# A change to a kernel

A Trainium2 kernel in raw Bass. Each change is traced through the code before it is run; then its result is given, and at the end why.

## The inputs

From the reference program:

~~~python
D_MODEL = 1024
BATCH = 1
SEQ = 512
DEPTH = 2
DN_HEADS = 4
DN_DK = 128
DN_DV = 128
DN_CONV = 4
DN_CHUNK = 64
DN_WIDTH = DN_HEADS * DN_DV
POOL_WINDOWS = (2, 4, 8, 16)
POOL_GROUP = 128
POOL_WIDTH = POOL_GROUP * len(POOL_WINDOWS)
SA_HEADS = 4
SA_HEAD_DIM = 128
SA_WIDTH = SA_HEADS * SA_HEAD_DIM
IDX_HEADS = 4
IDX_DIM = 64
TOPK_MAX = 256
Q_BLOCK = 128
ROPE_THETA = 10000.0
NORM_EPS = 1e-6
N_BRANCH = 3
BRANCH_WIDTH = 512
SPLIT_SIZES = (DN_WIDTH, DN_WIDTH, DN_WIDTH, DN_WIDTH, DN_HEADS, DN_HEADS,
               POOL_WIDTH, POOL_WIDTH,
               SA_WIDTH, SA_WIDTH, SA_WIDTH, SA_WIDTH, IDX_HEADS * IDX_DIM, IDX_DIM, IDX_HEADS,
               N_BRANCH * D_MODEL)
IN_WIDTH = sum(SPLIT_SIZES)
DEPTH_2 = 1
N_HEADS = 8
N_KV = 2
HEAD_DIM = 64
HPG = N_HEADS // N_KV
NSA_WIDTH = N_HEADS * HEAD_DIM
KV_WIDTH = N_KV * HEAD_DIM
ROPE_DIM = HEAD_DIM // 4
ROPE_THETA_2 = 500000.0
CMP_BLOCK = 32
CMP_STRIDE = 16
SLC_BLOCK = 64
N_SLC = 16
WINDOW = 512
def setup_inputs(seed=0):
    out = dict(first_inputs(seed))
    for name, value in second_inputs(seed + 1).items():
        if name != "x":
            out[name + "_2"] = value
    return out
def setup_inputs(seed=0):
    import zlib
    import numpy as np
    out = dict(_drawn_inputs(seed))
    spreads = {}
    factors = {'gate_b': 8.0,
     'dn_onorm': 5.524,
     'q_norm': 8.0,
     'k_norm': 8.0,
     'norm1_w_2': 8.0,
     'q_norm_w_2': 8.0,
     'k_norm_w_2': 21.816,
     'phi_k_pos_2': 64.0,
     'phi_v_pos_2': 194.68,
     'conv_b_2': 11.097,
     'lru_ba_2': 64.0,
     'lru_bx_2': 47.536,
     'norm2_w_2': 19.763}
    for name, (base, spread) in spreads.items():
        noise = np.random.default_rng([zlib.crc32(name.encode()), seed]).standard_normal(out[name].shape)
        drawn = base * np.exp(spread * noise) if base else spread * noise
        out[name] = jnp.asarray(drawn.astype(out[name].dtype))
    for name, factor in factors.items():
        out[name] = (out[name] * factor).astype(out[name].dtype)
    return out
~~~

## The kernel

This version passes the check below. Parts that the changes do not touch are left out, as marked.

~~~python
import math
from contextlib import ExitStack
import numpy as np
import concourse.bass as bass
from concourse import mybir
F32 = mybir.dt.float32
F32R = mybir.dt.float32r
ACT = mybir.ActivationFunctionType
ALU = mybir.AluOpType
AXX = mybir.AxisListType.X
T = 512
D = 1024
# ... lines 13 to 72 left out
    for n, key in enumerate(keys):
# ... lines 74 to 115 left out
        self.at, self.parts, self.n = {}, [], 0
    def add(self, name, a):
        a = np.asarray(a, np.float32)
        a = a.reshape(128, -1)
        self.at[name] = (self.n, self.n + a.shape[1])
        self.parts.append(a)
        self.n += a.shape[1]
    def array(self):
        return np.ascontiguousarray(np.concatenate(self.parts, axis=1))
def rope_np(seq, dim, theta):
    inv = theta ** (-np.arange(0, dim, 2, dtype=np.float32) / np.float32(dim))
    ang = np.arange(seq, dtype=np.float32)[:, None] * inv[None, :].astype(np.float32)
    return np.cos(ang).astype(np.float32), np.sin(ang).astype(np.float32)
def constants():
    c = Packed()
    i = np.arange(128)
    c.add("ident", np.eye(128))
    c.add("ones", np.ones((128, 128)))
    c.add("mean", np.full((128, 128), 1.0 / 128.0))
    c.add("first", np.broadcast_to(i[:, None] % 32 == 0, (128, 128)))
    c.add("blk", (i[:, None] // 64 == i[None, :] // 64))
    c.add("decay", np.where(i[:, None] <= i[None, :], 0.0, NEG))
    reset = np.ones((128, T))
    reset[:, ::128] = 0.0
    c.add("reset", reset)
    cnt = np.zeros((4, 16), np.float32)
    for g, w in enumerate((2, 4, 8, 16)):
        cnt[g] = np.float32(1.0) / np.minimum(np.arange(1, 17), w).astype(np.float32)
    c.add("count", np.broadcast_to(cnt[None], (128, 4, 16)))
    c.add("eps", np.full((128, 1), EPS))
# ... lines 146 to 175 left out
    at, n = {}, 0
# ... lines 177 to 184 left out
        at[name] = (n, n + k)
        n += k
    return at, n
def pack_columns(I):
    at, n = column_names()
# ... lines 190 to 210 left out
    swapped = np.concatenate([np.arange(8, 16), np.arange(8), np.arange(16, 64)])
# ... lines 212 to 217 left out
    put("lam", chunks(I["lru_lambda_2"][0]))
# ... lines 219 to 222 left out
    def then_inc(self, sem, n=1):
        return self
NOTHING = Nothing()
SHARED = {
    "pe_heads": "dn_mm tp gl h_g h_kk dn_up on_up h_w h_kv h_r h_uw sc_w sc_s sc_o on_mm",
    "pe_rows": "norm_mm qk_mean q2_mm k2_mm pl_mm lru_mm",
    "pe_attend": "sel_mm sp_s sp_t sp_o ns_s ns_t ns_o cm_s cm_t",
    "pe_compress": "ph_mm c_tr c_out ck_mm",
# ... lines 231 to 243 stand in the diff
    "dve_sums": "acc acc2 f_sq",
# ... lines 245 to 248 left out
        self.nc, self.stack, self.counting = nc, stack, True
# ... lines 250 to 262 left out
    def sig(self, name, *key, by=1):
        s = self.sem(name)
        if not name.startswith("free"):
            of = SEM_OF.get(name, name)
            self.n[of] = self.n.get(of, 0) + by
            if self.counting:
                assert (name, key) not in self.value, (name, key)
                self.value[(name, key)] = self.n[of]
        if self.counting:
            assert (name, key) not in self.used, (name, key)
            self.used.add((name, key))
        assert (name, key) in self.value, (name, key)
        return s, by
    def dma(self, name, *key):
        return self.sig(name, *key, by=16)
    def at(self, name, *key):
        return (None, 0) if self.counting else (self.sem(name), self.value[(name, key)])
# ... lines 280 to 287 left out
    def wait_ge(self, sem, value):
        if self.e is not None and self.passed.get(sem.name, 0) < value:
            self.passed[sem.name] = value
            self.e.wait_ge(sem, value)
    def dma(self, out, in_):
        return NOTHING if self.e is None else self.e.dma_start(out, in_)
class Vec(Lane):
    def tt(self, out, a, b, op):
        return NOTHING if self.e is None else self.e.tensor_tensor(out, a, b, op)
    def ts(self, out, a, s1, op0, s2=None, op1=None):
        if self.e is None:
            return NOTHING
        if s2 is None:
            return self.e.tensor_scalar(out, a, s1, None, op0)
        return self.e.tensor_scalar(out, a, s1, s2, op0, op1)
    def stt(self, out, a, s, b, op0, op1):
        return NOTHING if self.e is None else self.e.scalar_tensor_tensor(out=out, in0=a, scalar=s, in1=b, op0=op0, op1=op1)
    def cp(self, out, a):
        return NOTHING if self.e is None else self.e.tensor_copy(out, a)
# ... lines 307 to 320 left out
class Act(Lane):
    both = False
    def act(self, out, a, func, scale=1.0, bias=None, acc=None):
        if self.e is None:
            return NOTHING
        if func == ACT.Ln and not self.both:
            self.e.preload_act_table_set("natural_log_exp_and_others")
        if func in (ACT.Ln, ACT.Tanh):
            self.both = func == ACT.Ln
        kw = {}
        if bias is not None:
            kw["bias"] = bias
        if acc is not None:
            kw["accum_out"] = acc
        return self.e.activation(out, a, func, scale=scale, **kw)
    def cp(self, out, a):
        return NOTHING if self.e is None else self.e.activation(out, a, ACT.Copy)
    def tables(self):
        self.both = True
# ... lines 340 to 342 left out
    def mm(self, out, lhsT, rhs, start, stop, share=False):
        return NOTHING if self.e is None else self.e.matmul(out, lhsT, rhs, start=start, stop=stop, skip_group_check=share)
# ... lines 345 to 366 left out
def lagged(jobs):
    live = []
    def advance():
        live[:] = [g for g in live if next(g, "end") != "end"]
    for product, follow in jobs:
        next(product)
        advance()
        yield
        next(product, None)
        advance()
        if next(follow, "end") != "end":
            live.append(follow)
        yield
    while live:
        advance()
        yield
def idle(n):
    for _ in range(n):
        yield
def both(a, b):
    while True:
        x, y = next(a, "end"), next(b, "end")
        if x == "end" and y == "end":
            return
        yield
RSTD = (ACT.Ln, ACT.Exp)
def build(nc, units, consts, tabA, tabB, cols, poolw, lruw, phi1, phi2, x_in, x_out, cpack, apack, bpack):
    keys = plan()
    place = {key: n for n, key in enumerate(keys)}
    n_units = len(keys)
    n_cst = cpack.at["causal"][0]
    names, _ = column_names()
    ctx = ExitStack()
    bk = Counts(nc, ctx)
    sig, dma, at, nth = bk.sig, bk.dma, bk.at, bk.nth
    def done(*key):
        return at("unit", place[key])
# ... lines 404 to 414 stand in the diff
    wh = [sb(f"wh{i}", [128, U], F32R) for i in range(NS)]
    wl = [sb(f"wl{i}", [128, U], F32R) for i in range(NS)]
    nacc, nr = sb("nacc", [128, T]), sb("nr", [128, T])
    sCs = ExitStack()
    sCr = sb("sCr", [128, 2, 4, 128], F32R, stack=sCs)
    sCs.close()
    pads = sb("pads", [128, 2, 16 + T])
    pad = [pads[:, i, :] for i in range(2)]
# ... lines 423 to 426 left out
    cd_d = consts[:, n_cst:cpack.n]
# ... lines 428 to 432 left out
    layer = []
    for l in range(2):
        L = Tiles()
        layer.append(L)
        xstack.close()
        lay, dn, dtmp, p3, p4 = ExitStack(), ExitStack(), ExitStack(), ExitStack(), ExitStack()
        L.yA = sb(f"yA{l}", [128, 4, T], stack=lay)
        L.bias3 = sb(f"bias{l}", [128, 256 + 384 + 512], stack=lay)
        L.wi = sb(f"wi{l}", [128, 4, 4], stack=lay)
        L.qi, L.ki = sb(f"qi{l}", [128, 2, T], stack=dn), sb(f"ki{l}", [128, T], stack=dn)
        L.rw = sb(f"rw{l}", [128, T], stack=dn)
        L.tpc = sb(f"tpc{l}", [128, 2, 4, 4], stack=dn)
        L.gcol = sb(f"gcol{l}", [128, 2, 4, 4], stack=dn)
        L.egl = sb(f"egl{l}", [128, 4, 4], stack=dn)
        L.qf, L.kf, L.vf = [sb(f"{n}f{l}", [128, 4, T], stack=dn) for n in "qkv"]
        L.hb2 = sb(f"hb{l}", [128, 24], stack=dn)
        L.aT = sb(f"aT{l}", [128, 4, 4, 128], stack=dtmp)
        L.lT = sb(f"lT{l}", [128, 4, 4, 128], stack=dtmp)
        L.kd = L.lT
        L.ik, L.iks = [L.lT[:, c, :, :].rearrange("p a b -> p (a b)") for c in range(2)]
        L.X0 = sb(f"X0{l}", [128, 4, 4, 128], stack=dtmp)
        L.vn, L.Sx = L.X0[:, 0, :, :], [L.X0[:, 1 + i, :, :] for i in range(2)]
        L.XT0 = sb(f"XT0{l}", [128, 4, 4, 128], stack=dtmp)
        L.Y = [sb(f"Y{e}{l}", [128, T], stack=dtmp) for e in range(2)]
        L.ER = sb(f"ER{l}", [128, 4, T], stack=dtmp)
        L.E, L.R = [L.ER[:, e, :] for e in range(2)], [L.ER[:, 2 + e, :] for e in range(2)]
        kv = sb(f"kv{l}", [128, 4, T], stack=dtmp)
        L.kb, L.vb = [kv[:, e, :] for e in range(2)], [kv[:, 2 + e, :] for e in range(2)]
        L.M, L.inv = kv[:, 0:2, :].rearrange("p a (j i) -> p (a j) i", i=32), kv[:, 2:4, :]
        L.X, L.XT = L.inv[:, 0, :].rearrange("p (i c) -> p i c", c=16), L.inv[:, 1, :].rearrange("p (c i) -> p c i", i=32)
        L.aa4 = L.E + L.R
        L.aa4k = [L.aT[:, c, :, :].rearrange("p a b -> p (a b)") for c in range(4)]
# ... lines 465 to 470 stand in the diff
        sb(f"dr_index{l}", [128, 3, T], stack=dr)
        L.rwr = sb(f"rwr{l}", [128, T], F32R, stack=dr)
        sb(f"dr_small{l}", [128, 80], stack=dr)
        sb(f"dr_q{l}", [128, 4, T], stack=dr)
        L.kfr, L.vfr = [sb(f"{n}fr{l}", [128, 4, T], F32R, stack=dr) for n in "kv"]
        dr.close()
        lr = ExitStack()
        L.Lxr = [sb(f"Lxr{l}{i}", [128, T], F32R, stack=lr) for i in range(3)]
        lr.close()
        L.Lx = [sb(f"Lx{l}{i}", [128, T], stack=p3) for i in range(3)]
        L.qs, L.ks = [sb(f"{n}{l}", [128, 4, T], stack=p3) for n in ("qs", "ks")]
        sb(f"gapa{l}", [128, 80], stack=p3)
        L.acc = sb(f"acc{l}", [128, 8, T], stack=p3)
        L.cdg = sb(f"cdg{l}", [128, 128], stack=p3)
        L.pw = sb(f"pw{l}", [128, 4, 128], stack=p3)
        L.m8 = sb(f"m8{l}", [128, 16], stack=p3)
        L.st2 = sb(f"stat{l}", [128, 8], stack=p3)
        L.gt = [sb(f"gt{l}0", [128, T], stack=p3)]
        sb(f"gapy{l}", [128, 104], stack=p3)
        L.yh, L.yl = [sb(f"{n}{l}", [128, 4, T], F32R, stack=p3) for n in ("yh", "yl")]
        L.vs, L.zc = [sb(f"{n}{l}", [128, 4, T], stack=p3) for n in ("vs", "zc")]
        L.Px = sb(f"Px{l}", [128, 5 * 384], stack=p3)
# ... lines 493 to 495 left out
        L.mh, L.ml = [sb(f"{n}{l}", [128, 8, T], F32R, stack=p4) for n in ("mh", "ml")]
# ... lines 497 to 503 left out
    k2 = sb("k2", [128, 2, T], stack=b2)
    vt = sb("vt", [128, 4, 280], stack=b2)
    gs = sb("gs", [128, 4, 24], stack=b2)
# ... lines 507 to 512 left out
    oh, ol = [sb(n, [128, 8, T], F32R, stack=ov) for n in ("oh", "ol")]
# ... lines 514 to 517 left out
    lts = sb("lt", [128, 4, T], stack=b2)
    lt = [lts[:, i, :] for i in range(4)]
# ... lines 520 to 546 left out
    yh2, yl2 = oh[:, 0:4, :], ol[:, 0:4, :]
    xts["A"], xts["B"] = xts[1], xt2
    xcs, rr, ii, aa, gy = [lt[0], nacc], lt[1], lt[2], lt[3], nr
    kept_tiles = [kept4[:, i, :] for i in range(4)] + [nacc, nr, tmp[0], tmp[1]]
    raw = {w: (hh, hl) for w in ("in", 0, "A")} | {"B": (oh, ol)}
    def C(name):
        a, b = cpack.at[name]
        return cst[:, a:b]
# ... lines 555 to 557 left out
    def TB(name):
        a, b = bpack.at[name]
        return tabs[:, a:b]
# ... lines 561 to 566 stand in the diff
    wide = lambda ap: ap.unsqueeze(1).broadcast_to([128, 4, 128])
    sq4 = lambda i: slice(128 * i, 128 * i + 128)
# ... lines 569 to 573 left out
    feeds = {"in": "n0", 0: "n1", "A": "nA", "B": "nB"}
    blocks4 = [(h, b) for h in range(4) for b in range(4)]
    heads2 = [(b, j, c, 2 if b < 2 else 1) for b in range(4) for j in range(2) for c in range(0, 4, 2 if b < 2 else 1)]
    ends2 = {n: (b, j) for n, (b, j, c, w) in enumerate(heads2) if c + w == 4}
    sC5 = sC.rearrange("p (g b c n) -> p g b c n", g=2, b=4, c=4)
    sC3 = sC.rearrange("p (h n) -> p h n", n=32)[:, :, 0:31]
    G2 = [slice(0, 64), slice(64, 128)]
# ... lines 581 to 588 left out
    def row_tiles(c):
        return tmp[c % 2], pad[c % 2][:, 16:16 + T], (nacc, nr)[c % 2]
# ... lines 591 to 603 left out
    def low(g, k):
# ... lines 605 to 607 left out
    def tensor_program(e):
        pe = Ten(e)
        used, held = [0], [()] * 8
        def take(*key):
# ... lines 612 to 614 left out
            pe.wait_ge(*at("lo", n))
            return n
        def bank(b, *key):
            if held[b]:
                pe.wait_ge(*at(f"free{b}", *held[b]))
            held[b] = key
            bk.turn(f"free{b}", *key)
            return banks[b][:]
        def prod3(out, n, w, xh, xl, first, last):
# ... lines 624 to 629 stand in the diff
            for k in range(8):
                pe.wait_ge(*low(g, k))
                t = prod3(o, n, sq4(k), hh[:, k, :], hl[:, k, :], k == 0, k == 7)
                if k == 3:
                    yield
            t.then_inc(*sig("unit", n))
        def quad(key, frees, ready, xh, xl, after_k=None, then=None):
            start = 0
            if key == ("gq", 0):
# ... lines 639 to 653 left out
                pe.wait_ge(*at("lo", n))
            for k in range(start, 8):
# ... lines 656 to 665 left out
                t.then_inc(*(sig("unit", n) if k % 2 else sig("pass", *key, k)))
                if k == after_k:
                    then()
# ... lines 669 to 676 stand in the diff
                t = pe.mm(out[:, sq4(i)], lhsT[:, sq4(i)], rhs(i), True, True)
            return t
# ... lines 679 to 683 left out
                    pass
        def proj(l):
# ... lines 686 to 693 stand in the diff
                for kind, i in rows_and_gates():
                    if kind == "row":
                        yield tile(("p", l, 3080 + 128 * i), row_bank(i), ("qk", l, i), g), row(i)
                    else:
                        yield tile(gate_key(l, i), gate_bank(i), ("gate", l, i), g), idle(1)
            yield from lagged(jobs())
        def sums(b, x, name, *key):
            o = bank(b, name, *key)
            for c, q in enumerate(Q4):
                t = pe.mm(o[q, :], ones[:, 0:32], x[c][:], True, True)
# ... lines 704 to 821 left out
        def front3(l):
# ... lines 823 to 852 left out
            def jobs():
                for i in range(4):
                    yield tile(("p", l, 2568 + 128 * i), 0, ("pg", l, i), g), idle(1)
                    yield tile(("p", l, 2056 + 128 * i), 1, ("pl", l, i), g), pooled(i)
                for c in range(4):
                    yield tile(("p", l, 1536 + 128 * c), c % 2, ("ga", l, c), g), idle(1)
# ... lines 859 to 909 left out
                t.then_inc(*sig("unit", n))
# ... lines 911 to 934 stand in the diff
                        pe.mm(o, hh[:, k, sq4(b)], wh[i][:, w], k == 0, False)
                        pe.mm(o, hl[:, k, sq4(b)], wh[i][:, w], False, False)
                        t = pe.mm(o, hh[:, k, sq4(b)], wl[i][:, w], False, k == 7)
# ... lines 938 to 944 stand in the diff
            yield
            o = bank(4, "ge")
            pe.wait_ge(*at("cz", 1))
            for i in range(8):
                pe.wait_ge(*at(f"ph{i % 3}", i))
                for k in range(2):
                    for j, r in enumerate(G2):
# ... lines 952 to 986 left out
                p = tile(("c2", 1304 + 128 * c), 0, ("xc", c), "nA")
# ... lines 988 to 993 left out
                p = tile(("c2", 2328 + 128 * c), gelu_bank(c), ("g1", c), "nA")
# ... lines 995 to 998 left out
            p = tile(("c2", 4376), 0, ("gm", 0), "nA")
# ... lines 1000 to 1007 left out
                yield from tile(("c2", 4376 + 128 * m), m % 2, ("gm", m), "nA")
# ... lines 1009 to 1011 left out
                    yield from tile(("c2", 4760 + 128 * m), (m + 3) % 2, ("gm", m + 3), "nA")
                    yield
                if m > 5:
                    yield from tile(("c2", 3352 + 128 * (m - 2)), m % 2, ("kept", m - 2), "nA")
# ... lines 1016 to 1026 left out
                yield from tile(("c2", 3352 + 128 * m), m % 2, ("kept", m), "nA")
                yield
        def nsa():
# ... lines 1030 to 1048 left out
            def turned(n):
                b, j, c, w = u[n]
                for g in range(2):
                    o = bank(5 + g, "ns_p", n, g)
                    pe.wait_ge(*at("ns_n", n, g))
                    for i in range(b + 1):
                        for k in range(w):
                            x = 128 * (b + 1) * k + 128 * i
                            t = pe.tr(o[:, sq4(w * i + k)], Ln2r[2 * (n % 2) + g][:, x:x + 128], identr[:])
                    t.then_inc(*sig("ns_t", n, g))
# ... lines 1059 to 1137 left out
    def scalar_program(e):
        ac = Act(e)
        used, split = [0], [0]
        def ahead(n):
            while split[0] < min(n, n_units):
# ... lines 1143 to 1147 left out
                ac.cp(wh[u % NS][:], stage[u % NS][:]).then_inc(*sig("hi", u))
# ... lines 1149 to 1153 left out
        def tile(key):
            take(*key)
            yield
        def rnorm(out, src, b, ln_key, name, *key, scale=1.0):
            ac.act(out, src, ACT.Ln, scale, eps).then_inc(*sig(f"free{b}", *ln_key))
# ... lines 1159 to 1162 left out
        def square(w, k):
            x = xts[w][:, k, :]
            if k == 0:
                ac.act(norm_sum(w)[:], x, ACT.Square, D ** -0.5).then_inc(*sig("sq", w, 0))
            else:
                if k > 4:
                    ac.wait_ge(*at("nacc", w, k - 4))
                ac.act(tmp[k % 4][:], x, ACT.Square, D ** -0.5).then_inc(*sig("sq", w, k))
# ... lines 1171 to 1176 stand in the diff
                else:
                    ahead(used[0] + AHEAD - 1)
                if not rooted and 2 * j > turn_of[w]:
                    ac.wait_ge(*at("norm_mm", w))
                    ac.act(nr[:], banks[7][:], ACT.Ln, 1.0, eps).then_inc(*sig("free7", "norm", w))
                    ac.wait_ge(*at("free7", "norm", w))
# ... lines 1183 to 1185 left out
                while rooted and split_k < 2 * j:
# ... lines 1187 to 1189 left out
                    ac.cp(hh[:, k, :], tmp[k % 4][:]).then_inc(*sig("hh", g, k))
# ... lines 1191 to 1202 left out
        def front1(l):
# ... lines 1204 to 1208 left out
            for c in range(12):
# ... lines 1210 to 1218 left out
                if c == 0:
                    ac.wait_ge(*done("small", l))
                    ac.cp(L.ik[64:128, :], banks[4][64:128, :]).then_inc(*sig("ik", l))
# ... lines 1222 to 1225 left out
                ac.act(th[:], cv[:], ACT.Tanh, 0.5).then_inc(*sig("conv_th", l, c))
                if c >= 4:
                    f, h = c // 4 - 1, c % 4
                    ac.wait_ge(*at("conv_v", l, c - 4, 4))
                    ac.act((L.aa4, L.aa4k)[f][h][:], (L.qf, L.kf)[f][:, h, :], ACT.Square, 0.5).then_inc(*sig("dn_sq", l, f, h))
        def proj(l):
            def index_q(c):
                x = row_tiles(c)[0]
                if c == 0:
                    ac.wait_ge(*at("conv_v", l, 11, 4))
                ac.wait_ge(*done("p", l, 5128 + 128 * c))
                ac.cp(x[:], banks[c][:]).then_inc(*sig(f"free{c}", "iq", l, c))
                yield
            def row(c):
                b, (x, _, x2) = row_bank(c), row_tiles(c)
                ac.wait_ge(*done("p", l, 3080 + 128 * c))
                if c < 2:
                    ac.wait_ge(*at("qi", l, c))
                else:
                    ac.wait_ge(*at(f"spill{c % 2}", "qk", l, c - 2))
# ... lines 1246 to 1251 stand in the diff
                yield
            def gate_of(j):
                ac.wait_ge(*done(*gate_key(l, j)))
                ac.wait_ge(*(at("conv_v", l, 11, 4) if j < 6 else at(f"spill{gate_at(j)}", "gate", l, j - 2)))
                gate(l, j)
                yield
            def jobs():
                for c in range(2):
                    yield tile(("p", l, 5128 + 128 * c)), index_q(c)
                for kind, i in rows_and_gates():
                    if kind == "row":
                        yield tile(("p", l, 3080 + 128 * i)), row(i)
                    else:
                        yield tile(gate_key(l, i)), gate_of(i)
            yield from lagged(jobs())
        def delta(l):
            L, aa4 = layer[l], layer[l].aa4
            ac.wait_ge(*at("hb2", l))
# ... lines 1270 to 1274 left out
            ac.wait_ge(*at("small_v", l, 1))
# ... lines 1276 to 1353 left out
        def front3(l):
# ... lines 1355 to 1398 left out
            def jobs():
                for g in range(4):
                    yield tile(("p", l, 2568 + 128 * g)), gate_of(g)
                    yield tile(("p", l, 2056 + 128 * g)), pooled(g)
                for c in range(4):
                    yield tile(("p", l, 1536 + 128 * c)), gated(c)
# ... lines 1405 to 1427 left out
        def sparse(l):
# ... lines 1429 to 1431 left out
            for n in range(len(u) + 4):
                if 2 <= n <= len(u) + 1:
# ... lines 1434 to 1437 left out
                    ac.cp(to, banks[s][:, 0:128 * (b + 1)].rearrange("p (a b) -> p a b", b=128)).then_inc(*sig(f"free{s}", "sp_p", l, n - 2))
# ... lines 1439 to 1444 left out
        def out(key, w):
            for j in range(4):
                take(key[0] + "q", *key[1:], j)
            for m in range(8):
                if m >= 4:
                    take(*key, m)
# ... lines 1451 to 1458 stand in the diff
            yield
            yield
        def proj2():
            def query(c):
# ... lines 1463 to 1469 stand in the diff
                yield
            def key(j):
                x = onT[:, j, :]
# ... lines 1473 to 1479 stand in the diff
            yield from lagged(jobs())
            for j in range(3):
                take("v2", j)
                for b in range(4):
                    if j == 2:
                        ac.wait_ge(*(at("vtok2", b) if b < 3 else done("v2", 2)))
                        ac.cp(vt[:, b, :], banks[b][:, 0:280]).then_inc(*sig(f"free{b}", "vt", b))
                        ac.wait_ge(*at(f"free{b}", "vt", b))
                        ac.act(gs[:, b, :], vt[:, b, 256:280], ACT.Tanh, 0.5).then_inc(*sig("gs_a", b))
                yield
        def compress():
            yield from idle(3 + 8)
            ac.wait_ge(*at("ph_mm", 7))
            ac.cp(ge[0][:], banks[4][:, 0:256]).then_inc(*sig("free4", "ge"))
            ac.wait_ge(*at("free4", "ge"))
            ac.act(ge[1][:], ge[0][:], ACT.Square).then_inc(*sig("cg_a", 0))
# ... lines 1496 to 1701 left out
        lam = col[:, names["lam"][0]:names["lam"][1]]
# ... lines 1703 to 1716 left out
    def vector_program(e):
        dv = Vec(e)
        def low_half(out, src, high, feed, k):
            dv.wait_ge(*at("hh", feed, k))
            dv.tt(out, src, high.bitcast(F32), ALU.subtract).then_inc(*sig("hl", feed, k))
        def square(w, k):
            if k > 0:
                dv.wait_ge(*at("sq", w, k))
                if k > 1:
                    dv.wait_ge(*at("nacc", w, k - 1))
                a = norm_sum(w)
                dv.tt(nacc[:] if k == 7 else a[:], a[:], tmp[k % 4][:], ALU.add).then_inc(*sig("nacc", w, k))
        def raw_low(w, k):
            dv.wait_ge(*at("xh", w, k))
# ... lines 1731 to 1736 stand in the diff
                    if k >= 4:
                        dv.wait_ge(*at("hh", g, k - 4))
                        dv.wait_ge(*low(g, k - 4))
# ... lines 1740 to 1743 left out
        def halve(g, low, high, acc, m):
            dv.wait_ge(*at("hh", g, m))
            dv.stt(low[:, m, :], acc[:, m, :], 0.5, high[:, m, :].bitcast(F32), ALU.mult, ALU.subtract).then_inc(*sig("hl", g, m))
        def rope(out, src, rotated, s1, cos, sin, free, name, *key):
            dv.tt(s1, rotated, sin, ALU.mult).then_inc(*sig(*free))
            dv.tt(out, src, cos, ALU.mult).then_inc(*sig("rope", name, *key))
            dv.wait_ge(*at(*free))
            dv.wait_ge(*at("rope", name, *key))
            dv.tt(out, out, s1, ALU.add).then_inc(*sig(name, *key))
        def index(out, x, xs, swapped, name, *key):
            dv.wait_ge(*swapped)
            dv.tt(out, x[:], TA("cosI"), ALU.mult).then_inc(*sig("rope", name, *key, 0))
            dv.tt(xs, xs, TA("sinI"), ALU.mult).then_inc(*sig("rope", name, *key, 1))
            dv.wait_ge(*at("rope", name, *key, 1))
            dv.tt(out, out, xs, ALU.add).then_inc(*sig(name, *key))
        def front1(l):
# ... lines 1760 to 1778 left out
            for c in range(12):
                b = 4 + (c + 1) % 4
                cv, th = conv_tiles(c)
                dv.wait_ge(*at("conv_0", l, c))
                for i in range(1, 4):
                    if i > 1:
                        dv.wait_ge(*at("conv_v", l, c, i - 1))
                    t = dv.stt(cv[:, i:T], banks[b][:, 0:T - i], K(f"conv{l}", 4 * c + 3 - i), cv[:, i:T], ALU.mult, ALU.add)
                    t.then_inc(*(sig("conv_v", l, c, i) if i < 3 else sig(f"free{b}", "conv", l, c)))
                small(c)
                dv.wait_ge(*at("conv_th", l, c))
                dv.stt((L.qf, L.kf, L.vf)[c // 4][:, c % 4, :], th[:], 1.0, cv[:], ALU.add, ALU.mult).then_inc(*sig("conv_v", l, c, 4))
        def proj(l):
            L = layer[l]
# ... lines 1793 to 1796 left out
            def index_q(c):
                x, xs, _ = row_tiles(c)
                yield
                yield
                index(L.qi[:, c, :], x, xs, at(f"swap{c}", "iq", l, 96), "qi", l, c)
            def row(c):
# ... lines 1803 to 1812 stand in the diff
                dv.wait_ge(*at("qk_n", l, c, 2))
                dv.wait_ge(*at("qk_r", l, c))
                dv.tt(x[:], x[:], x2[:], ALU.mult).then_inc(*sig("qk_o", l, c))
            def jobs():
                for c in range(2):
                    yield idle(1), index_q(c)
                for kind, i in rows_and_gates():
                    yield idle(1), row(i) if kind == "row" else idle(1)
            yield from lagged(jobs())
        def delta(l):
            L, aa4 = layer[l], layer[l].aa4
            yield
            for f in range(2):
# ... lines 1826 to 1832 left out
                if f == 0:
                    z1, z2 = L.Y
                    dv.wait_ge(*at("small_a", l, 3))
                    dv.wait_ge(*at("small_v", l, 1))
                    dv.stt(z1[R1, :], z1[R1, :], 0.0, z2[R1, :], ALU.max, ALU.add).then_inc(*sig("small_v", l, 2))
# ... lines 1838 to 1980 left out
        def front3(l):
# ... lines 1982 to 2037 left out
            def jobs():
                for g in range(4):
                    yield idle(1), gate_of(g)
                    yield idle(1), pooled(g)
                for c in range(4):
                    yield idle(1), gated(c)
# ... lines 2044 to 2073 left out
        def sparse(l):
            L, u = layer[l], blocks4
            yield from idle(8)
            for n in range(len(u) + 4):
# ... lines 2078 to 2081 left out
                if n < len(u):
# ... lines 2083 to 2092 left out
                    dv.ts(x, x, sm, ALU.mult).then_inc(*sig("sp_n", l, n))
# ... lines 2094 to 2108 left out
        def proj2():
            dv.wait_ge(*at("tab", "B"))
# ... lines 2111 to 2121 stand in the diff
                dv.wait_ge(*at(*name, 2))
                dv.wait_ge(*root)
                dv.tt(out, out, a, ALU.mult).then_inc(*sig(*last))
# ... lines 2125 to 2135 stand in the diff
            yield from lagged(jobs())
            for j in range(3):
                if j < 2:
                    windows(j)
                else:
                    for b in range(4):
                        dv.wait_ge(*at("gs_a", b))
                        dv.ts(gs[:, b, :], gs[:, b, :], 1.0, ALU.add, 0.5, ALU.mult).then_inc(*sig("gs", b))
# ... lines 2144 to 2300 left out
        def squares_low(half, j):
            dv.wait_ge(*at("fh", half, j))
            dv.tt(fl[:, j, :], tmp[j % 4][:], fh[:, j, :].bitcast(F32), ALU.subtract).then_inc(*sig("fl", half, j))
        def ffn():
            for half in range(2):
                for j in range(16):
                    r = tmp[j % 4]
                    if half == 0 and j < 4:
                        dv.wait_ge(*low("nB", 4 + j))
# ... lines 2310 to 2316 left out
                for m in range(8):
                    x = xt2[:, m, :]
                    dv.wait_ge(*done("f2", 2 * half + 1, m))
                    if half == 1:
                        dv.wait_ge(*at(f"free{m % 4}", "f2", 0, m))
                    dv.tt(x, x, banks[m % 4][:], ALU.add).then_inc(*sig(f"free{m % 4}", "f2", half, m))
        dv.set(pad[1][:], 0.0).then_inc(*sig("warm"))
        dv.wait_ge(*at("col"))
        for k in range(8):
            raw_low("in", k)
            if k > 0:
                square("in", k - 1)
        square("in", 7)
        dv.wait_ge(*at("consts"))
        dv.set(colx[:], 0.0).then_inc(*sig("colx"))
        dv.cp(identr[:], ident).then_inc(*sig("identr"))
        for l in range(2):
            L = layer[l]
            norm(("in", 0)[l])
# ... lines 2336 to 2342 left out
        lam = col[:, names["lam"][0]:names["lam"][1]]
        ba, bx = [col[:, names[n][0]:names[n][1]] for n in ("ba", "bx")]
        dv.wait_ge(*at("colx"))
        dv.ts(lc[:, 8:16], lam, -1.0, ALU.mult, 0.0, ALU.max).then_inc(*sig("lam", 0))
        dv.wait_ge(*at("lam_a", 2))
        dv.wait_ge(*at("lam", 0))
        dv.tt(lc[:, 8:16], lc[:, 8:16], lc[:, 0:8], ALU.add).then_inc(*sig("lam", 1))
        dv.wait_ge(*at("lam", 1))
# ... lines 2351 to 2370 left out
    def pool_program(e):
# ... lines 2372 to 2385 left out
        def tile():
            take()
            yield
        def norm(w):
            g = feeds[w]
            last = max(4, turn_of[w] + 1) // 2 + 1
# ... lines 2392 to 2437 left out
        for l in range(2):
            norm(("in", 0)[l])
            take(13)
            def jobs():
                for _ in range(30):
                    yield tile(), idle(1)
# ... lines 2444 to 2451 left out
    def sync_program(e):
# ... lines 2453 to 2465 left out
        def tile():
            take()
            yield
        def proj(l):
# ... lines 2470 to 2489 left out
            def jobs():
                for c in range(2):
                    yield tile(), index_q(c)
                for kind, i in rows_and_gates():
                    yield tile(), row(i) if kind == "row" else gate(i)
# ... lines 2495 to 2538 left out
        def proj2():
# ... lines 2540 to 2548 left out
            def key(j):
                sp.wait_ge(*at(f"free{6 + j}", "k2", j))
                swap8(k2[:, j, :], onT[:, j, :], f"swapk{j}")
                yield
            def jobs():
                for j in range(4):
                    yield tile(), plain(j) if j < 2 else key(j - 2)
# ... lines 2556 to 2678 left out
def layouts(I):
    x = np.ascontiguousarray(I["x"][0].reshape(T, 8, 128).transpose(2, 1, 0))
    cpack, apack, bpack = constants(), tables_a(), tables_b()
# ... lines 2682 to 2702 left out
~~~

## The check

Each version is built for the chip and then run in the instruction-level simulator with its race detector on. The run must end, and the outputs must be finite and agree with the reference within bounds. A version can fail by a data race, a semaphore race, a deadlock, NaN or inf, wrong values, a read of memory that it has not written, or a refusal by the build. The simulator fills memory that was never written with NaN and refuses most reads of bytes that still belong to an earlier tile. The race detector takes semaphore waits and drains, with what follows from them, as order. Queue order serves between TensorE's matmuls and transposes, except in the row-tile case below; on another engine it does not order a compute instruction's write after an earlier compute instruction's read, whatever the distance. It also counts as data races, when nothing orders them, two engines on one PSUM bank and 32-partition quadrant, reads included; two matmuls from different row tiles of one tiling mode into one bank and quadrant; and two Pool instructions in which different Q7 cores both read or both write the same 16 partitions, the cores being counted from each operand's start partition. A wait on an engine's compute instruction covers its earlier compute instructions. Most reads of SBUF or PSUM bytes last written under another tensor's name are refused, padding included.

## Change 1, to the kernel above

~~~diff
--- before.py
+++ after.py
@@ -231,13 +231,13 @@
     "pe_tiles": "vtok vtok2 br nup",
     "act_small": "small_a lam_a",
     "act_heads": "dn_sq dn_r on_sq on_r egl gexp h_eg h_dt h_vb h_xt",
-    "act_rows": "pl_p qk_sq qk_r q2_sq q2_r k2_sq k2_r conv_0 conv2_0 conv_th zc_a pl_a ga_a gelu_a rec_a",
+    "act_rows": "sum_hi qk_hi q2_hi k2_hi pl_p qk_sq qk_r q2_sq q2_r k2_sq k2_r conv_0 conv2_0 conv_th zc_a pl_a ga_a gelu_a rec_a",
     "act_attend": "sel_r sp_e ns_e cm_e gs_a",
     "act_compress": "cg_a ck_sq ck_r",
     "pool_zero": "vcz0 sC0",
     "dve_small": "colx identr rw0 hb2 small_v hn gcol lam kz0 gs",
     "dve_heads": "h_e h_n h_k vn0 sc_e inv",
-    "dve_rows": "qi ki qk_n qk_o q2_n q2r k2_n k2r rope conv_v conv2 gelu rec_v",
+    "dve_rows": "sum_lo qk_lo q2_lo k2_lo qi ki qk_n qk_o q2_n q2r k2_n k2r rope conv_v conv2 gelu rec_v",
     "dve_attend": "top sel sp_r sp_n ns_r ns_n cm_v cm_n",
     "dve_pool": "pl_v pl_m pl_u pl_z yAg",
     "dve_compress": "cz cg ck_n kcr",
@@ -404,11 +404,17 @@
     def sb(name, shape, dt=F32, stack=ctx):
         return stack.enter_context(nc.sbuf_tensor(name, shape, dt))
     banks = [ctx.enter_context(nc.psum_tensor(f"bank{i}", [128, 512], F32)) for i in range(8)]
+    crs = ExitStack()
+    cstr = sb("cstr", [128, 640], F32R, stack=crs)
+    crs.close()
     cst = sb("cst", [128, n_cst])
     identr = sb("identr", [128, 128], F32R)
     col = sb("col", [128, cols.shape[1]])
     colx = sb("colx", [128, 96])
     hh, hl = sb("hh", [128, 8, T], F32R), sb("hl", [128, 8, T], F32R)
+    tms = ExitStack()
+    tmpr = [sb(f"tmpr{i}", [128, T], F32R, stack=tms) for i in range(2)]
+    tms.close()
     tmp = [sb(f"tmp{i}", [128, T]) for i in range(4)]
     NS, AHEAD = 3, 3
     stage = [sb(f"st{i}", [128, U]) for i in range(NS)]
@@ -465,6 +471,7 @@
         L.m8s = sb(f"m8s{l}", [128, 8], stack=dtmp)
         L.scs = sb(f"scs{l}", [128, T], stack=dtmp)
         L.cdiag = sb(f"cdiag{l}", [128, 128], stack=dtmp)
+        L.sqh, L.sql = [sb(f"{n}{l}", [128, T], F32R, stack=dtmp) for n in ("sqh", "sql")]
         dtmp.close()
         dn.close()
         dr = ExitStack()
@@ -561,6 +568,7 @@
     def K(name, i=0, rows=slice(0, 128)):
         return col[rows, names[name][0] + i:names[name][0] + i + 1]
     ident, ones, mean, blk, eps = C("ident"), C("ones"), C("mean"), C("blk"), C("eps")
+    onesr, meanr, blkr = [cstr[:, cpack.at[n][0]:cpack.at[n][1]] for n in ("ones", "mean", "blk")]
     first = C("first")
     lc = colx[:, 8:48]
     f4 = lambda ap: ap.rearrange("p (a b) -> p a b", a=4)
@@ -624,6 +632,9 @@
             pe.mm(out, wh[n % NS][:, w], xh, first, False)
             pe.mm(out, wh[n % NS][:, w], xl, False, False)
             return pe.mm(out, wl[n % NS][:, w], xh, False, last)
+        def summed(out, exact, high, low):
+            pe.mm(out, exact, high, True, False)
+            return pe.mm(out, exact, low, False, True)
         def tile(key, b, free, g):
             n = take(*key)
             o = bank(b, *free)
@@ -669,8 +680,12 @@
         def norm(w, frees):
             def total():
                 pe.wait_ge(*at("consts"))
-                pe.wait_ge(*at("nacc", w, 7))
-                pe.mm(bank(7, "norm", w), ones, nacc[:], True, True).then_inc(*sig("norm_mm", w))
+                if w == "in":
+                    pe.wait_ge(*at("nacc", w, 7))
+                    pe.mm(bank(7, "norm", w), ones, nacc[:], True, True).then_inc(*sig("norm_mm", w))
+                else:
+                    pe.wait_ge(*at("sum_lo", w))
+                    summed(bank(7, "norm", w), onesr, tmpr[0][:], tmpr[1][:]).then_inc(*sig("norm_mm", w))
             quad(quads[w], frees, lambda k: at("xl", w, k), *raw[w], turn_of[w], total)
         def blocks(out, lhsT, rhs):
             for i in range(4):
@@ -686,8 +701,9 @@
             g = f"n{l}"
             def row(c):
                 yield
-                pe.wait_ge(*at("qk_sq", l, c))
-                pe.mm(bank(3, "qk_mean", l, c), mean, row_tiles(c)[2][:], True, True).then_inc(*sig("qk_mean", l, c))
+                yield
+                pe.wait_ge(*at("qk_lo", l, c))
+                summed(bank(3, "qk_mean", l, c), meanr, layer[l].sqh[:], layer[l].sql[:]).then_inc(*sig("qk_mean", l, c))
             def jobs():
                 for c in range(2):
                     yield tile(("p", l, 5128 + 128 * c), c, ("iq", l, c), g), idle(1)
@@ -911,24 +927,23 @@
         def proj2():
             def query(c):
                 yield
-                pe.wait_ge(*at("q2_sq", c))
-                pe.mm(bank(4, "q2_mm", c), blk, tmp[c % 2][:], True, True).then_inc(*sig("q2_mm", c))
+                yield
+                pe.wait_ge(*at("q2_lo", c))
+                summed(bank(4, "q2_mm", c), blkr, oh[:, c, :], ol[:, c, :]).then_inc(*sig("q2_mm", c))
             def key(j):
                 yield
-                pe.wait_ge(*at("k2_sq", j))
-                pe.mm(bank(5, "k2_mm", j), blk, tmp[2 + j][:], True, True).then_inc(*sig("k2_mm", j))
-            def jobs():
-                for j in range(4):
-                    yield (tile(("c2", (512, 640, 768, 1024)[j]), 6 + j % 2, (("kv", "k2")[j // 2], j % 2), "nA"),
-                           both(query(j), idle(1) if j < 2 else key(j - 2)))
-            yield from lagged(jobs())
-            for b in range(4):
-                bank(b, "vt", b)
-            for j in range(3):
+                yield
+                pe.wait_ge(*at("k2_lo", j))
+                summed(bank(5, "k2_mm", j), blkr, oh[:, 4 + j, :], ol[:, 4 + j, :]).then_inc(*sig("k2_mm", j))
+            def tokens(j):
                 n = take("v2", j)
                 i = n % NS
                 k0, k1 = 3 * j, min(8, 3 * j + 3)
                 for b in range(4):
+                    if j == 0:
+                        bank(b, "vt", b)
+                    if b == 2:
+                        yield
                     o = banks[b][:, 0:280]
                     for k in range(k0, k1):
                         w = slice(280 * (k - k0), 280 * (k - k0) + 280)
@@ -938,7 +953,13 @@
                     if j == 2 and b < 3:
                         t.then_inc(*sig("vtok2", b))
                 t.then_inc(*sig("unit", n))
-                yield
+            def jobs():
+                for j in range(4):
+                    yield (tile(("c2", (512, 640, 768, 1024)[j]), 6 + j % 2, (("kv", "k2")[j // 2], j % 2), "nA"),
+                           both(query(j), idle(1) if j < 2 else key(j - 2)))
+                for j in range(3):
+                    yield tokens(j), idle(1)
+            yield from lagged(jobs())
         def compress():
             yield
             yield
@@ -1171,6 +1192,9 @@
         def norm(w):
             key, g = quads[w], feeds[w]
             rooted, split_k = False, 0
+            if w != "in":
+                ac.wait_ge(*at("nacc", w, 7))
+                ac.cp(tmpr[0][:], nacc[:]).then_inc(*sig("sum_hi", w))
             for j in range(5):
                 if j < 4:
                     take(*key, j)
@@ -1246,6 +1270,10 @@
                 ac.cp(x[:], banks[b][:]).then_inc(*sig(f"free{b}", "qk", l, c))
                 ac.wait_ge(*at(f"free{b}", "qk", l, c))
                 ac.act(x2[:], x[:], ACT.Square).then_inc(*sig("qk_sq", l, c))
+                if c > 0:
+                    ac.wait_ge(*at("qk_mean", l, c - 1))
+                ac.act(layer[l].sqh[:], x[:], ACT.Square).then_inc(*sig("qk_hi", l, c))
+                yield
                 yield
                 ac.wait_ge(*at("qk_mean", l, c))
                 rnorm(x2[:], banks[3][:], 3, ("qk_mean", l, c), "qk_r", l, c)
@@ -1451,8 +1479,10 @@
                 ac.wait_ge(*at(f"free{m}", "x", w, m))
                 square("A" if w == 1 else w, m)
                 raw_high("A" if w == 1 else w, m)
-        def headnorm(x, a, width, sq, mm, b, r):
+        def headnorm(x, a, width, sq, mm, b, r, high, hi):
             ac.act(a[:, 0:width], x, ACT.Square, 0.125).then_inc(*sig(*sq))
+            ac.act(high, x, ACT.Square, 0.125).then_inc(*sig(*hi))
+            yield
             yield
             ac.wait_ge(*at(*mm))
             rnorm(a[:, 0:width], banks[b][:, 0:width], b, mm, *r)
@@ -1463,7 +1493,7 @@
                 ac.wait_ge(*at(f"free{c}", "q2", c))
                 if c >= 2:
                     ac.wait_ge(*at("q2r", c - 2))
-                yield from headnorm(lt[c][:], tmp[c % 2], T, ("q2_sq", c), ("q2_mm", c), 4, ("q2_r", c))
+                yield from headnorm(lt[c][:], tmp[c % 2], T, ("q2_sq", c), ("q2_mm", c), 4, ("q2_r", c), oh[:, c, :], ("q2_hi", c))
             def plain(j):
                 ac.wait_ge(*done("c2", (512, 640)[j]))
                 ac.cp((kc, vc)[j][:], banks[6 + j][:]).then_inc(*sig(f"free{6 + j}", "kv", j))
@@ -1473,7 +1503,7 @@
                 ac.wait_ge(*done("c2", (768, 1024)[j]))
                 ac.cp(x, banks[6 + j][:]).then_inc(*sig(f"free{6 + j}", "k2", j))
                 ac.wait_ge(*at(f"free{6 + j}", "k2", j))
-                yield from headnorm(x, tmp[2 + j], T, ("k2_sq", j), ("k2_mm", j), 5, ("k2_r", j))
+                yield from headnorm(x, tmp[2 + j], T, ("k2_sq", j), ("k2_mm", j), 5, ("k2_r", j), oh[:, 4 + j, :], ("k2_hi", j))
             def jobs():
                 for j in range(4):
                     yield tile(("c2", (512, 640, 768, 1024)[j])), both(query(j), plain(j) if j < 2 else key(j - 2))
@@ -1731,6 +1761,9 @@
             dv.stt(raw[w][1][:, k, :], xts[w][:, k, :], K(norm_of[w], k), raw[w][0][:, k, :].bitcast(F32), ALU.mult, ALU.subtract).then_inc(*sig("xl", w, k))
         def norm(w):
             x, g = xts[w], feeds[w]
+            if w != "in":
+                dv.wait_ge(*at("sum_hi", w))
+                dv.tt(tmpr[1][:], nacc[:], tmpr[0][:].bitcast(F32), ALU.subtract).then_inc(*sig("sum_lo", w))
             dv.wait_ge(*at("nrb", w))
             for k in range(9):
                 if k < 8:
@@ -1803,10 +1836,12 @@
                 x, xs, x2 = row_tiles(c)
                 w = "q" if c < 4 else "k"
                 yield
+                dv.wait_ge(*at("qk_hi", l, c))
+                dv.tt(L.sql[:], x2[:], L.sqh[:].bitcast(F32), ALU.subtract).then_inc(*sig("qk_lo", l, c))
                 dv.wait_ge(*at(f"swap{c % 2}", "qk", l, c, 64))
-                dv.wait_ge(*at("qk_sq", l, c))
                 dv.stt(x[:], x[:], K(f"{w}n{l}"), TA("cosA"), ALU.mult, ALU.mult).then_inc(*sig("qk_n", l, c, 0))
                 dv.stt(xs, xs, K(f"{w}swap{l}"), TA("sinA"), ALU.mult, ALU.mult).then_inc(*sig("qk_n", l, c, 1))
+                yield
                 yield
                 dv.wait_ge(*at("qk_n", l, c, 1))
                 dv.tt(x[:], x[:], xs, ALU.add).then_inc(*sig("qk_n", l, c, 2))
@@ -2111,11 +2146,13 @@
             for c in range(4):
                 dv.wait_ge(*quad_done(c, "q2q"))
                 dv.tt(lt[c][:], banks[c][:], nr[:], ALU.mult).then_inc(*sig(f"free{c}", "q2", c))
-            def turned(out, x, w, ws, cos, sin, a, name, swapped, squared, root, last):
+            def turned(out, x, w, ws, cos, sin, a, name, swapped, squared, root, last, low, high, lo):
+                dv.wait_ge(*squared)
+                dv.tt(low, a, high.bitcast(F32), ALU.subtract).then_inc(*sig(*lo))
                 dv.wait_ge(*swapped)
-                dv.wait_ge(*squared)
                 dv.stt(x, x, w, cos, ALU.mult, ALU.mult).then_inc(*sig(*name, 0))
                 dv.stt(out, out, ws, sin, ALU.mult, ALU.mult).then_inc(*sig(*name, 1))
+                yield
                 yield
                 dv.wait_ge(*at(*name, 1))
                 dv.tt(out, out, x, ALU.add).then_inc(*sig(*name, 2))
@@ -2125,11 +2162,11 @@
             def query(c):
                 yield
                 yield from turned(q2[:, c, :], lt[c][:], K("qn2"), K("qswap2"), TB("cos"), TB("sin"), tmp[c % 2][:],
-                                  ("q2_n", c), at("swapq", 72), at("q2_sq", c), at("q2_r", c), ("q2r", c))
+                                  ("q2_n", c), at("swapq", 72), at("q2_hi", c), at("q2_r", c), ("q2r", c), ol[:, c, :], oh[:, c, :], ("q2_lo", c))
             def key(j):
                 yield
                 yield from turned(k2[:, j, :], onT[:, j, :], K("kn2", 1 + j), K("kswap2", 1 + j), TB("cos"), TB("sin"), tmp[2 + j][:],
-                                  ("k2_n", j), at(f"swapk{j}", 72), at("k2_sq", j), at("k2_r", j), ("k2r", j))
+                                  ("k2_n", j), at(f"swapk{j}", 72), at("k2_hi", j), at("k2_r", j), ("k2r", j), ol[:, 4 + j, :], oh[:, 4 + j, :], ("k2_lo", j))
             def jobs():
                 for j in range(4):
                     yield idle(1), both(query(j), idle(1) if j < 2 else key(j - 2))
~~~

### Trace

1. Hunks, in order.
- SHARED: `sum_hi qk_hi q2_hi k2_hi` join `act_rows`; `sum_lo qk_lo q2_lo k2_lo` join `dve_rows`.
- Allocation: `cstr` [128, 640] F32R in `crs`, closed before `cst`; `tmpr[0..1]` [128, 512] F32R in `tms`, closed before `tmp`.
- Layer tiles: `sqh`, `sql` at the end of `dtmp`.
- Views `onesr, meanr, blkr` over `cstr`.
- Tensor helper `summed`: two matmuls into one bank.
- Tensor `norm`: for w other than "in", bank 7 comes from `onesr`, `tmpr`.
- Tensor `proj` row: bank 3 from `meanr`, `sqh`, `sql`, one yield later.
- Tensor `proj2`: banks 4 and 5 from `blkr`, `oh`, `ol`; the token loop moves into `tokens(j)` inside `lagged`.
- Scalar: `sum_hi`, `qk_hi`, `q2_hi`, `k2_hi` writes and extra yields.
- Vector: `sum_lo`, `qk_lo`, `q2_lo`, `k2_lo` subtractions and extra yields.

2. Shared semaphores. Do the new names belong to one issuing engine each? `sum_hi`, `qk_hi`, and the headnorm `hi` are signalled only by `ac`; the `lo` names only by `dv`. Each group already belongs to its engine, and `sig` numbers them through `self.n[of]`. The keys (w), (l, c), (c), (j) are unique, so the assertion on repeated keys holds.

3. `tmpr` over `tmp[0]`, `tmp[1]`. Both pairs begin at the same address, 2048 bytes a tile. The last squares before a norm use tmp[k % 4]: k=4 in tmp[0], k=5 in tmp[1], k=7 in tmp[3]. Scalar waits `at("nacc", w, 7)` before `ac.cp(tmpr[0][:], nacc[:])`, and nacc 7 follows Vector's reads of k=4, 5 and 6. Vector waits `sum_hi`, then writes `tmpr[1]`. Who writes under these names before the reads? `tmpr[0]` is written by Scalar and `tmpr[1]` by Vector, and Tensor waits `sum_lo`, which follows `sum_hi`. Later `tmp` tiles are written in Vector's norm after `dv.wait_ge(*at("nrb", w))`; the lines between that and `norm_mm` are partly left out, but nr comes from bank 7, after the product.

4. The row schedule, for adjacent rows. In `lagged`, a follower runs segment 0 at the end of job m, segment 1 in the middle of job m+1, and segment 2 near its end, ahead of segment 0 of follower m+1.
- Scalar row c: segment 0 copies, squares to x2, waits `qk_mean` c-1 when c > 0, and writes `sqh`; segment 1 is empty; segment 2 waits `qk_mean` c.
- Vector row c: segment 1 waits `qk_hi` c and writes `sql`; segment 3 does the sum.
- Tensor row c: segment 2 waits `qk_lo` c and multiplies.
For c=0 the chain is qk_hi 0, qk_lo 0, qk_mean 0, qk_r 0. For c=1, Scalar's wait on qk_mean 0 was already passed in segment 2 of row 0. The last row, c=7, follows the same order. No cycle appears in the printed lines; `rows_and_gates` and the bank choice are left out.

5. Can `sqh` or `sql` be overwritten while bank 3's product reads them? Scalar's `ac.wait_ge(*at("qk_mean", l, c - 1))` precedes the new `sqh`. Vector writes `sql` only after `qk_hi` c, which was issued past that wait, so it is ordered too. Vector reads x2 in the subtraction, and `rnorm` overwrites x2 only after `qk_mean` c, hence after `qk_lo` c. The removed `dv.wait_ge(*at("qk_sq", l, c))` is replaced by the wait on `qk_hi`, a later Scalar instruction: a wait on an engine's compute instruction covers its earlier compute instructions. That suspicion is answered.

6. `summed` as accumulation: `True, False` then `False, True` on the same [128, 512] range of one bank. The Trainium skill's PSUM page says that the first matmul of a group clears the written bits and the next adds where they are set. Both products cover the same columns, so the sum is right. 512 fp32 columns fill exactly one 2 KiB bank.

7. The constants as operands. `constants()` adds ident, ones, mean, first, blk, each 128 wide: ones at 128:256, mean at 256:384, blk at 512:640. So `cstr` of 640 columns covers all three views and no access is out of bounds. Stack closing puts `cst` at the same address, so the bytes would be the right numbers: 1.0, 1/128 and 0/1.

8. Who writes those bytes under the name `cstr` before the first read? Searching every added line for a write to `cstr`, `onesr`, `meanr` or `blkr`: there is none. The name occurs in the allocation, in the view line, and as `onesr`, `meanr`, `blkr` inside the `summed` calls, all reads. The hidden load of the constants was not changed, and it existed before `cstr` did, so it can only write `cst`. Vector reads `ident` through `C(...)`, which is `cst[:, a:b]`, after `at("consts")`. So columns 0:640 were last written under `cst`. The check refuses most reads of bytes last written under another tensor's name.

9. Comparison with the other F32R operands in view. `identr` has its own tile and is filled by `dv.cp(identr[:], ident)`. `wh` is filled by `ac.cp`, and `tmpr`, `sqh`, `sql` by instructions naming them. `sCr`, `kfr` and `Lxr` also lie over other tiles, but decide nothing about `cstr`. `cstr` provably has no writer.

10. When is the first such read? The opening `norm("in")` keeps `ones` and `nacc` in F32. Layer 0's `proj` then reaches row 0: `summed(bank(3, "qk_mean", l, c), meanr, ...)`. It reads `cstr` columns 256:384, on every schedule. `onesr` follows at norm 0 and `blkr` at proj2.

11. The remaining places. In `proj2`, `tokens(j)` claims banks 0 to 3 with `bank(b, "vt", b)` at j=0, each immediately before its first product, so the waits on the free banks are kept. It yields once at b == 2, which matches the two-step product of `lagged`. Scalar's token part starts after its own `lagged` ends; its waits are for Tensor products that need query or key followers already issued by Scalar. No cycle shows. In `turned`, the subtraction reads `a` before `rnorm` overwrites it, through `lo` and then the `mm` wait. What last used the bytes of `oh` and `ol` before proj2 is left out. The space added per layer is 4 KiB in `dtmp`; the total cannot be formed.

12. Weighing: the waits and arithmetic of the split sums hold where they are printed. The certain fault is `cstr`, an alias placed over `cst` that nothing writes under its own name, read first by row 0 of layer 0 on any schedule. The forecast is a refused read of bytes that belong to another tensor. A refusal at build over F32R operands without a rounding writer is the less likely alternative, since no printed line shows such a check.

Verdict before the run: it reads memory that it has not written, or goes out of bounds (chance of passing: 6 in 100).

### Result

The version read memory that it had not written, or went out of bounds.

~~~text
RuntimeError: Attempt to read data for sbuf tensor cstr (id: 6) accessed memory that's potentially conflicting with
  - cst (line 405, 
~~~

## Trying a fix

Step 8 found it: the message's reader is `cstr` (id: 6), the conflicting owner `cst`; line 405 belongs to the cut `cst` entry. A rounding copy must write `cstr`, and every later read of those 640 columns must use that name; no space is added.

~~~diff
--- before.py
+++ after.py
@@ -236,5 +236,5 @@
     "act_compress": "cg_a ck_sq ck_r",
     "pool_zero": "vcz0 sC0",
-    "dve_small": "colx identr rw0 hb2 small_v hn gcol lam kz0 gs",
+    "dve_small": "cstr colx identr rw0 hb2 small_v hn gcol lam kz0 gs",
     "dve_heads": "h_e h_n h_k vn0 sc_e inv",
     "dve_rows": "sum_lo qk_lo q2_lo k2_lo qi ki qk_n qk_o q2_n q2r k2_n k2r rope conv_v conv2 gelu rec_v",
@@ -559,5 +559,5 @@
     def C(name):
         a, b = cpack.at[name]
-        return cst[:, a:b]
+        return cstr[:, a:b].bitcast(F32) if b <= 640 else cst[:, a:b]
     def TA(name):
         a, b = apack.at[name]
@@ -681,4 +681,5 @@
             def total():
                 pe.wait_ge(*at("consts"))
+                pe.wait_ge(*at("cstr"))
                 if w == "in":
                     pe.wait_ge(*at("nacc", w, 7))
@@ -2366,5 +2367,7 @@
         square("in", 7)
         dv.wait_ge(*at("consts"))
+        dv.cp(cstr[:], cst[:, 0:640]).then_inc(*sig("cstr"))
         dv.set(colx[:], 0.0).then_inc(*sig("colx"))
+        dv.wait_ge(*at("cstr"))
         dv.cp(identr[:], ident).then_inc(*sig("identr"))
         for l in range(2):
~~~

The copy gives columns 0:640 a writer named `cstr`; `C` sends F32 readers there, and Tensor and Vector wait before their first printed uses. The values are exact in F32R. Remaining risks are a left-out early reader that waits only for `consts`, a direct left-out read of `cst` below column 640, and a hidden race on `sqh`, `sql`, `oh` or `ol`. No SBUF is added, so passing is more likely than not. Chance of passing: 66 in 100.

The patched version passed the check.

The run confirms that the copy, the redirected `C` and the two waits pass together; the patched version was not run on a chip. The patch supplies the missing writer under the name `cstr` and gives up no part of the change. The copy writes each value over itself at the same address, so the products read the same numbers as before it; what it satisfies is the checker's rule on names. "A rounding copy must write `cstr`" is too strong: the rule asks only that the last write be under the name that is read, so constants in F32R tiles of their own, written under their own names, would also meet it, if they fit. The forecast's fears about left-out reads did not materialize.

## Why change 1 failed

The checker's rule decides: most reads of bytes last written under another tensor's name are refused, this read of `cstr` among them. Before the change `ones`, `mean` and `blk` were read through `C` as slices of `cst`, the name they were loaded under.

On a chip the address would hold 1.0, 1/128 and 0 or 1, loaded before `at("consts")` was passed, and all are powers of two or zero. Likely only the checker objects; not run.

The trace in hindsight. The forecast was right. Step 8 decided it: it searched for a writer, found none, and applied the rule on tensor names. Steps 7 and 10, on the columns and the likely first reader, hold, though the message names no instruction. Step 4 leans on the left-out `rows_and_gates` for the last row, step 3 on left-out lines of Vector's norm, and step 8 on a left-out load, though an older load cannot name `cstr`. Step 11 is wrong on one detail: for b == 2 at j=0 the claim `bank(b, "vt", b)` comes before the `yield`, so it does not stand immediately before that bank's first product; the wait is kept all the same. The result settles the doubt in step 12 about a refusal at build. The patched version leaves the waits found sound in steps 4, 5 and 11 as they were and passed, which supports them in the simulator.

To carry over. When a change lays a second tensor name over bytes of an existing tile, find for each read, under either name, the last write of those bytes and see whether it was made under the name that is read; for most reads, matching addresses and values do not satisfy this checker.
